# A change to a kernel

A Trainium2 kernel in Tile for eight cores. Each change is traced through the code before it is run; then its result is given, and at the end why.

## The inputs

From the reference program:

~~~python
D_MODEL = 1024
BATCH = 1
SEQ = 1024
DEPTH = 2
D_SSD = 1024
SSD_HEAD_DIM = 64
SSD_HEADS = D_SSD // SSD_HEAD_DIM
SSD_GROUPS = 4
SSD_STATE = 128
D_CONV = 5
CONV_CH = D_SSD + 2 * SSD_GROUPS * SSD_STATE
CHUNK = 128
D_FNO = 512
FNO_GROUPS = 4
FNO_GROUP_DIM = D_FNO // FNO_GROUPS
N_MEM = 256
MEM_HEADS = 4
D_MEM = 512
MEM_HEAD_DIM = D_MEM // MEM_HEADS
N_BRANCH = 3
EPS = 1e-6
IN_SIZES = (D_SSD, CONV_CH, 2 * SSD_HEADS, D_FNO, D_FNO, D_MEM, D_MEM, N_BRANCH * D_MODEL)
D_IN = sum(IN_SIZES)
kernel_name = "hybrid_ssd_fourier_memxattn_encoder"
_drawn_inputs = setup_float32
def setup_float32(seed: int = 0) -> dict:
    key = jax.random.key(0)
    ks = jax.random.split(key, 20)
    nrm = lambda k, shape, fan_in: jax.random.normal(k, shape, jnp.float32) * (fan_in ** -0.5)
    x = jax.random.normal(ks[0], (BATCH, SEQ, D_MODEL), jnp.float32)
    mem = jax.random.normal(ks[1], (BATCH, N_MEM, D_MODEL), jnp.float32)
    norm_g = 1.0 + 0.02 * jax.random.normal(ks[2], (DEPTH, D_MODEL), jnp.float32)
    w_in = nrm(ks[3], (DEPTH, D_MODEL, D_IN), D_MODEL)
    conv_w = nrm(ks[4], (DEPTH, D_CONV, CONV_CH), D_CONV)
    conv_b = 0.02 * jax.random.normal(ks[5], (DEPTH, CONV_CH), jnp.float32)
    dt0 = jnp.exp(jax.random.uniform(ks[6], (DEPTH, 2, SSD_HEADS), jnp.float32,
                                     math.log(1e-3), math.log(1e-1)))
    dt_bias = dt0 + jnp.log(-jnp.expm1(-dt0))
    a_log = jnp.log(jax.random.uniform(ks[7], (DEPTH, 2, SSD_HEADS), jnp.float32, 1.0, 16.0))
    d_skip = 1.0 + 0.1 * jax.random.normal(ks[8], (DEPTH, SSD_HEADS), jnp.float32)
    ssd_norm_g = 1.0 + 0.02 * jax.random.normal(ks[9], (DEPTH, D_SSD), jnp.float32)
    mem_norm_g = 1.0 + 0.02 * jax.random.normal(ks[10], (DEPTH, D_MODEL), jnp.float32)
    w_kv = nrm(ks[11], (DEPTH, D_MODEL, 2 * D_MEM), D_MODEL)
    p_ssd = nrm(ks[12], (DEPTH, D_SSD, D_MODEL), D_SSD)
    p_fno = nrm(ks[13], (DEPTH, D_FNO, D_MODEL), D_FNO)
    p_mem = nrm(ks[14], (DEPTH, D_MEM, D_MODEL), D_MEM)
    w_out = nrm(ks[15], (DEPTH, D_MODEL, D_MODEL), D_MODEL)
    final_g = 1.0 + 0.02 * jax.random.normal(ks[16], (D_MODEL,), jnp.float32)
    return {"x": x, "mem": mem, "norm_g": norm_g, "w_in": w_in, "conv_w": conv_w,
            "conv_b": conv_b, "dt_bias": dt_bias, "a_log": a_log, "d_skip": d_skip,
            "ssd_norm_g": ssd_norm_g, "mem_norm_g": mem_norm_g, "w_kv": w_kv,
            "p_ssd": p_ssd, "p_fno": p_fno, "p_mem": p_mem, "w_out": w_out,
            "final_g": final_g}
def setup_float32(seed=0):
    import zlib
    import numpy as np
    out = dict(_drawn_inputs(seed))
    spreads = {}
    factors = {'ssd_norm_g': 4.065, 'mem_norm_g': 8.0, 'final_g': 2.866}
    for name, (base, spread) in spreads.items():
        noise = np.random.default_rng([zlib.crc32(name.encode()), seed]).standard_normal(out[name].shape)
        drawn = base * np.exp(spread * noise) if base else spread * noise
        out[name] = __import__('jax').numpy.asarray(drawn.astype(out[name].dtype))
    for name, factor in factors.items():
        out[name] = (out[name] * factor).astype(out[name].dtype)
    return out
def setup_inputs():
    return {k: jnp.asarray(v).astype(jnp.bfloat16) for k, v in setup_float32(0).items()}
~~~

## The kernel

This version passes the check below. Parts that the changes do not touch are left out, as marked.

~~~python
import math
import ml_dtypes
import numpy as np
import concourse.bass as bass
from concourse import mybir
from concourse.kernels.custom_comms.mesh import tile_mesh_allgather_device
from concourse.kernels.custom_comms.operand import get_peer_info
from concourse.libnrt import ArmIdentity
AF = mybir.ActivationFunctionType
ALU = mybir.AluOpType
BF = mybir.dt.bfloat16
F32 = mybir.dt.float32
AX = mybir.AxisListType
RG = [list(range(8))]
EPS = 1e-6
def input_shard_spec():
    cores = ("core_a", "core_b", "hbm")
    return {"w_kv": (None, None, cores), "x": (None, cores, None)}
def _consts():
    i = np.arange(128)
    t, s = i[:, None], i[None, :]
    cst = np.concatenate(
# ... lines 23 to 45 left out
_CORES = {a.logical: a.pa for a in (ArmIdentity(k, n=128) for k in range(128))}
def node_core(logical):
    return _CORES[logical]
class Exchange:
    def __init__(self, tc, outs, stream):
        self.outs = outs
        self.cm = tc.collective(replica_groups=RG, shared_outs=outs, sems=len(outs), stream=stream)
        self.cc = self.cm.__enter__()
        self.sems = list(self.cc.sems)
    def send(self, j, src, **pattern):
        inc = self.cc.remote_dma_broadcast_einops(self.outs[j], src, remote_sem=self.sems[j], **pattern)
        self.cc.wait_inc(self.sems[j], inc, acquire=[self.outs[j]])
    def close(self):
        self.cm.__exit__(None, None, None)
GATHER = dict(repeat="R p f -> S p R f")
A2A = dict(rearrange="R P S F -> S P R F")
def kernel(tc, ins, outs):
    nc = tc.nc
    V, S, T, G = nc.vector, nc.scalar, nc.tensor, nc.gpsimd
# ... lines 65 to 71 left out
    x, mem = ins["x"], ins["mem"]
    from contextlib import ExitStack
    with ExitStack() as es:
        cp = es.enter_context(tc.sbuf_pool(name="const", bufs=1))
# ... lines 76 to 81 left out
        def ps32():
            return pp.tile([128, 512], F32, name="ps", tag="ps")
        def ps16():
            return pp.tile([128, 1024], BF, name="psb", tag="ps")
        es.enter_context(tc.manual_schedule(engines={
            mybir.EngineType.PE, mybir.EngineType.Activation, mybir.EngineType.DVE, mybir.EngineType.Pool, mybir.EngineType.SP}))
        x_own = cp.tile([128, 1024], BF, name="x_own")
        nc.sync.dma_start(out=x_own[:], in_=x[0, :, :])
        cst = cp.tile([128, 768], BF, name="cst")
# ... lines 91 to 93 left out
        prg = cp.tile([16, 128], BF, name="prg")
        nc.scalar.dma_start(out=prg[:, :], in_=ins["norm_g"].rearrange("i (k p) -> (i k) p", p=128))
        idf = cp.tile([128, 128], F32, name="idf")
        nc.scalar.dma_start(out=idf[:], in_=idf_d[:, :])
        memx = []
        for b in range(2):
            m = w2.tile([128, 1024], BF, name="memx", tag="cth")
            nc.sync.dma_start(out=m[:], in_=mem[0, b * 128:(b + 1) * 128, :])
            memx.append(m)
        mhalf = cp.tile([128, 4], F32, name="mhalf")
        G.memset(mhalf[:], -0.5)
        warm = w3.tile([128, 4], F32, name="warm", tag="rs_u")
# ... lines 106 to 112 left out
        def bulk_dma(out, in_):
# ... lines 114 to 120 left out
            for e in deps:
                tc.add_manual_dep(
# ... lines 123 to 126 left out
        def load_into(t, o, src):
            kt, n = src.shape[0] // 128, src.shape[1]
            sr = src.rearrange("(k p) n -> p k n", p=128)
            st = max(1, 1024 // n)
            for a in range(0, kt, st):
                b = min(kt, a + st)
                bulk_dma(t[:, o + a:o + b, 0:n], sr[:, a:b, :])
        W = [dict(), dict()]
        def load_ring(i, key):
            wi = w_in[i]
            if key == "wkv":
                t = rp.tile([128, 16, 128], BF, name="ring", tag="ring")
# ... lines 139 to 142 left out
            t = rp.tile([128, 8, 512], BF, name="ring", tag="ring")
# ... lines 144 to 160 left out
        def load_tp(i, key):
            wi = w_in[i]
            if key == "zd":
                t = wp.tile([128, 8, 264], BF, name="wz", tag="wz")
                load_into(t, 0, wi[:, bass.ds(gp * 256, 256)])
                raw = wp.tile([128, 8, 32], BF, name="wdt", tag="wdt")
# ... lines 167 to 173 left out
            else:
                o, n = {"x": (1024 + gp * 256, 256), "b": (2048 + gp * 128, 128), "c": (2560 + gp * 128, 128),
                        "u": (3104 + gp * 128, 128), "zf": (3616 + gp * 128, 128)}[key]
                t = wp.tile([128, 8, n], BF, name="w" + key, tag="w" + key)
                load_into(t, 0, wi[:, bass.ds(o, n)])
            W[i][key] = t
        def sel_dt(i):
            for d in range(2):
                G.tensor_copy(W[i]["zd"][:, :, 256 + 4 * d:260 + 4 * d], W[i]["raw"][:, :, bass.ds(d * 16 + gp * 4, 4)])
        RING = ["g0", "g1", "g2", "g3", "q", "zm", "g4", "g5", "p0", "p1", "s0", "s1", "o0", "o1"]
        RING1 = ["q", "zm", "g0", "g1", "g2", "g3", "g4", "g5"] + RING[8:]
        todo = [(0, k) for k in RING] + [(1, k) for k in RING1]
        def next_ring(n=1):
            for _ in range(n):
                if todo:
                    load_ring(*todo.pop(0))
        dftd = cp.tile([128, 256], BF, name="dftd")
        dftl = cp.tile([128, 4, 1024], BF, name="dftl")
        load_tp(0, "zd")
        gMb = cp.tile([128, 2, 8], BF, name="gMb")
        nc.sync.dma_start(out=gMb[:], in_=ins["mem_norm_g"].rearrange("i (p k) -> p i k", k=8))
        pall = ap.tile([14, 2048], BF, name="pall", tag="cu")
# ... lines 196 to 199 left out
        parm = cp.tile([128, 4], F32, name="parm")
        nc.sync.dma_start(out=parm[:], in_=parm_d[bass.ds(pid, 1), :].broadcast_to([128, 4]))
        par_f, npar_f, sgn_f = parm[:, 0:1], parm[:, 1:2], parm[:, 2:3]
        hp = cp.tile([128, 160], BF, name="hp")
# ... lines 204 to 206 left out
        yin = cp.tile([128, 8, 256], BF, name="yin")
        G.memset(yin[:], 0.0)
        def rms(chunks, engines=None):
            n = len(chunks)
            ss = w3.tile([128, 4], F32, name="ss", tag="ss")
# ... lines 212 to 217 left out
            u = w3.tile([128, 4], F32, name="rs_u", tag="rs_u")
# ... lines 219 to 221 left out
            r = w3.tile([128, 4], F32, name="rs_r", tag="rs_r")
            G.tensor_tensor(out=r[:, 0:1], in0=u[:, n - 1:n], in1=mhalf[:, 0:1], op=ALU.pow)
            return r
        def halves(xc):
            return [(xc[:, c * 512:(c + 1) * 512], 1.0 / 32) for c in range(2)]
        def thirds(xc):
            return [(xc[:, a:b], 1.0 / 32) for a, b in ((0, 512), (512, 768), (768, 1024))]
        last = [None]
        def diag_pair(r):
            dd_ = [w2.tile([128, 128], BF, name=f"dn{j}", tag=f"dn{j}") for j in range(2)]
            V.tensor_scalar(out=dd_[0][:], in0=idf[:], scalar1=r[:, 0:1], scalar2=None, op0=ALU.mult)
            V.scalar_tensor_tensor(out=dd_[1][:], in0=idf[:], scalar=r[:, 0:1], in1=dd_[0][:], op0=ALU.mult, op1=ALU.subtract)
            return dd_
        def transposed_steps(xc, dd_, step=False):
            p = last[0] = [ps32(), ps32()]
            for k in range(8):
                if k > 0:
                    yield
                for j, d in enumerate(dd_):
                    T.matmul(p[k // 4][:, (k % 4) * 128:(k % 4 + 1) * 128], lhsT=xc[:, bass.ds(k, 128, step=8)] if step else xc[:, k * 128:(k + 1) * 128], rhs=d[:],
                             start=(j == 0), stop=(j == len(dd_) - 1))
            yield
        def gscale(out, p, g):
            V.tensor_tensor(out=out[0], in0=p[0][:].rearrange("p (k t) -> p k t", k=4),
                            in1=g[:, 0:4].unsqueeze(2).broadcast_to([128, 4, 128]), op=ALU.mult)
            for k in range(4):
                S.activation(out[1][:, k, :], p[1][:, k * 128:(k + 1) * 128], AF.Copy, scale=g[:, 4 + k:5 + k])
        def open_hall():
            hall = [ap.tile([128, 8, 4, 128], BF, name="hall", tag=f"hall{j}") for j in range(2)]
            return hall, Exchange(tc, [hl[:].rearrange("p r k t -> p r (k t)") for hl in hall], "h")
        def make_hT(xc, i, hx):
# ... lines 253 to 257 left out
            xg = [w3.tile([128, 4, 128], F32, name="xg", tag="t") for j in range(2)]
# ... lines 259 to 263 left out
            hT = ap.tile([128, 8, 128], BF, name="hT", tag="hT")
# ... lines 265 to 268 left out
            ex.close()
            return hT, hall, f
        GT_ = cp.tile([128, 32], F32, name="gT")
        def norm_columns():
            p = ps16()
            T.transpose(p[:, 0:16], prg[:, :], ident[0:16, 0:16])
            V.tensor_copy(GT_[:, 0:16], p[:, 0:16])
        gN = [GT_[:, 0:8], GT_[:, 8:16]]
        gM = [GT_[:, 16:24], GT_[:, 24:32]]
        hx = open_hall()
        hT, hall, fence[0] = make_hT(x_own, 0, hx)
        V.tensor_copy(GT_[:, 16:32], gMb[:].rearrange("p i k -> p (i k)"))
        load_tp(0, "c")
        load_tp(0, "b")
        load_tp(0, "x")
        load_ring(0, "wkv")
        next_ring(1)
        load_tp(0, "u")
        next_ring(1)
        load_tp(0, "dft")
        load_tp(0, "zf")
        next_ring(3)
        kT = cp.tile([128, 4, 512], BF, name="kT")
        vn = cp.tile([128, 2, 4, 2, 128], BF, name="vn")
        mTt = ap.tile([128, 2, 8, 256], BF, name="memT", tag="M")
        mr = [rms(halves(memx[b]), (S, S) if b == 0 else (V, V)) for b in range(2)]
        sel_dt(0)
        mdiag = [diag_pair(r) for r in mr]
        def mem_transpose(b):
            yield from transposed_steps(memx[b], mdiag[b], True)
            for i in range(2):
                gscale([mTt[:, i, 4 * j:4 * j + 4, b * 128:(b + 1) * 128] for j in range(2)], last[0], gM[i])
        own = ap.tile([128, 512], BF, name="kvown", tag="fin")
        kvall = []
        def kv_project():
            p = ps32()
            for i in range(2):
                for k in range(8):
                    T.matmul(p[:, i * 256:(i + 1) * 256], lhsT=W[0]["wkv"][:, i * 8 + k, :], rhs=mTt[:, i, k, :], start=(k == 0), stop=(k == 7))
            V.tensor_copy(own[:], p[:])
            kvall.append(rp.tile([128, 8, 512], BF, name="kvall", tag="ring"))
            tile_mesh_allgather_device(tc, kvall[0][:], own[:], "R p f -> S p R f", replica_groups=RG, stream="f")
        PTt = cp.tile([128, 4, 14], F32, name="PT")
        def load_pt():
            p = ps16()
            for c, o in enumerate([gp * 256, gp * 256 + 128, 1024 + gp * 128, 1536 + gp * 128]):
                T.transpose(p[:, 14 * c:14 * c + 14], pall[:, bass.ds(o, 128)], ident[0:14, 0:14])
            pv = p[:, 0:56].rearrange("p (c e) -> p c e", c=4)
            V.tensor_scalar(out=PTt[:, :, 0:12], in0=pv[:, :, 0:12], scalar1=0.5, scalar2=None, op0=ALU.mult)
            V.tensor_copy(PTt[:, :, 12:14], pv[:, :, 12:14])
        def ssd_g(i, c):
            return PTt[:, c, 12 + i:13 + i]
        def make_dg(i, eng):
            dg = ap.tile([128, 3, 6, 128], BF, name="dg", tag="dg")
            for c in (2, 0, 1):
                for t in range(6):
                    e = 5 * i + t if t < 5 else 10 + i
                    eng.tensor_scalar(out=dg[:, c, t, :], in0=ident, scalar1=PTt[:, c, e:e + 1], scalar2=None, op0=ALU.mult)
            return dg
        dtb, aneg, diagD = [], [], []
        def load_hp():
            for i in range(2):
                b = cp.tile([128, 8], F32, name=f"dtb{i}")
                V.tensor_copy(b[:].rearrange("p (d h) -> p d h", d=2), hp[:, 32 * i:32 * i + 32].rearrange("p (d h) -> p d h", d=2)[:, :, bass.ds(gp * 4, 4)])
                dtb.append(b)
                a = cp.tile([128, 8], F32, name=f"aneg{i}")
                S.activation(a[:].rearrange("p (d h) -> p d h", d=2), hp[:, 64 + 32 * i:96 + 32 * i].rearrange("p (d h) -> p d h", d=2)[:, :, bass.ds(gp * 4, 4)], AF.Exp)
                V.tensor_scalar(out=a[:], in0=a[:], scalar1=-1.0, scalar2=None, op0=ALU.mult)
                aneg.append(a)
                dd = cp.tile([128, 256], BF, name=f"diagD{i}")
                for ct in range(2):
                    V.tensor_tensor(
                        out=dd[:, ct * 128:(ct + 1) * 128].rearrange("p (h c) -> p h c", h=2),
                        in0=ident.rearrange("p (h c) -> p h c", h=2),
                        in1=hp[:, bass.ds(128 + 16 * i + gp * 4 + 2 * ct, 2)].unsqueeze(2).broadcast_to([128, 2, 64]),
                        op=ALU.mult)
                diagD.append(dd)
        dgs = {}
        def kv_finish():
            V.tensor_copy(kT[:], kvall[0][:, 0:4, :])
            for i in range(2):
                p = ps16()
                for h in range(4):
                    for m in range(2):
                        o = (h * 2 + m) * 128
                        T.transpose(p[:, o:o + 128], kvall[0][:, 4 + h, i * 256 + m * 128:i * 256 + (m + 1) * 128], ident)
                S.activation(vn[:, i].rearrange("p h m d -> p (h m d)"), p[:], AF.Copy)
            next_ring(1)
        def mm8(out, lhs, rhs, n=8, k0=0, tot=8):
            for k in range(k0, k0 + n):
                T.matmul(out, lhsT=lhs(k), rhs=rhs(k), start=(k == 0), stop=(k == tot - 1))
        def filler(i, hT, hall, st):
            w = W[i]
            gt = ap.tile([128, 3, 1024], BF, name="gt", tag="gt")
            st["gt"] = gt
            def gate_steps(u):
                b, c = u // 2, u % 2
                p = ps32()
                for k in range(8):
                    T.matmul(p[:], lhsT=hT[:, k, :], rhs=w[f"g{u}"][:, k, :], start=(k == 0), stop=(k == 7))
                    if k < 7:
                        yield
                S.activation(gt[:, b, c * 512:(c + 1) * 512], p[:], AF.Tanh, scale=0.5)
                next_ring()
                yield
            def gate(u):
                for k, _ in enumerate(gate_steps(u)):
                    if k % 4 == 3:
                        yield
            st["gate_steps"] = gate_steps
            def spectrum():
                pv_ = ps32()
                for k in range(8):
                    T.matmul(pv_[:], lhsT=w["u"][:, k, :], rhs=st["hu"][k // 4][:, :, k % 4, :], start=(k == 0), stop=(k == 7))
                    if k == 3:
                        yield
                VT = st["VT"] = ap.tile([128, 512], BF, name="VT", tag="VT")
                S.activation(VT[:], pv_[:], AF.Copy)
                yield "spectrum"
            def fourier():
                VT = st["VT"]
                pzf = ps32()
                mm8(pzf[:], lambda k: w["zf"][:, k, :], lambda k: hall[k // 4][:, :, k % 4, bass.ds(par, 64, step=2)], 4)
                yield
                ABt = ap.tile([128, 4, 256], BF, name="ABt", tag="ABt")
                for a in range(2):
                    p = ps32()
                    for b in range(2):
                        lt = 2 * a + b
                        T.matmul(p[:, b * 256:(b + 1) * 256], lhsT=VT[:, lt * 128:(lt + 1) * 128], rhs=dftd[:], start=True, stop=True)
                    S.activation(ABt[:, 2 * a:2 * a + 2, :].rearrange("p a c -> p (a c)"), p[:], AF.Copy)
                mm8(pzf[:], lambda k: w["zf"][:, k, :], lambda k: hall[k // 4][:, :, k % 4, bass.ds(par, 64, step=2)], 4, 4)
                th = w2.tile([128, 512], F32, name="zfth", tag="cth")
                S.activation(th[:], pzf[:], AF.Tanh, scale=0.5)
                szf = w3.tile([128, 512], F32, name="szf", tag="t")
                V.scalar_tensor_tensor(out=szf[:], in0=th[:], scalar=1.0, in1=pzf[:], op0=ALU.add, op1=ALU.mult)
                yield
                py = ps32()
                n = 0
                for lt in range(4):
                    for b in range(2):
                        T.matmul(py[:], lhsT=ABt[:, lt, b * 128:(b + 1) * 128], rhs=dftl[:, lt, b * 512:(b + 1) * 512], start=(n == 0), stop=(n == 7))
                        n += 1
                    if lt == 1:
                        yield
                def finish():
                    fin = ap.tile([128, 512], BF, name="fin", tag="fin")
                    V.scalar_tensor_tensor(out=fin[:], in0=py[:], scalar=0.5, in1=szf[:], op0=ALU.mult, op1=ALU.mult)
                    st["fx"].send(0, fin[:].rearrange("p (s t) -> p s t", s=8), **A2A)
                    st["fx"].close()
                st["finish"] = finish
                yield "fno"
            def query():
                pq = ps32()
                for h in range(4):
                    mm8(pq[:, h * 128:(h + 1) * 128], lambda k: w["q"][:, k, h * 128:(h + 1) * 128], lambda k: hT[:, k, :])
                    if h == 1:
                        yield
                next_ring()
                qT = ap.tile([128, 512], BF, name="qT", tag="qT")
                S.activation(qT[:], pq[:], AF.Copy)
                qL = ap.tile([128, 512], BF, name="qL", tag="VT")
                V.tensor_tensor(out=qL[:], in0=pq[:], in1=qT[:], op=ALU.subtract)
                yield
                pzm = ps32()
                for h in range(2):
                    mm8(pzm[:, h * 128:(h + 1) * 128], lambda k: w["zm"][:, k, h * 128:(h + 1) * 128], lambda k: hT[:, k, :])
                yield
                mx = ap.tile([128, 4], F32, name="mx", tag="mx")
                sm = ap.tile([128, 4], F32, name="sm", tag="sm")
                Pr = st["Pr"] = ap.tile([128, 4, 256], BF, name="Pr", tag="Pr")
                SC = 128 ** -0.5
                for a in range(2):
                    p = ps32()
                    for b in range(2):
                        h = 2 * a + b
                        T.matmul(p[:, b * 256:(b + 1) * 256], lhsT=qT[:, h * 128:(h + 1) * 128], rhs=kT[:, h, i * 256:(i + 1) * 256], start=True, stop=False)
                        T.matmul(p[:, b * 256:(b + 1) * 256], lhsT=qL[:, h * 128:(h + 1) * 128], rhs=kT[:, h, i * 256:(i + 1) * 256], start=False, stop=True)
                    V.tensor_reduce(out=mx[:, 2 * a:2 * a + 2], in_=p[:].rearrange("p (h m) -> p h m", h=2), axis=AX.X, op=ALU.max)
                    V.tensor_scalar(out=mx[:, 2 * a:2 * a + 2], in0=mx[:, 2 * a:2 * a + 2], scalar1=-SC, scalar2=None, op0=ALU.mult)
                    for b in range(2):
                        h = 2 * a + b
                        S.activation(Pr[:, h, :], p[:, b * 256:(b + 1) * 256], AF.Exp, bias=mx[:, h:h + 1], scale=SC, accum_out=sm[:, h:h + 1])
                V.reciprocal(sm[:], sm[:])
                for h in range(4):
                    V.tensor_scalar(out=Pr[:, h, :], in0=Pr[:, h, :], scalar1=sm[:, h:h + 1], scalar2=None, op0=ALU.mult)
                yield
                for h in range(2, 4):
                    mm8(pzm[:, h * 128:(h + 1) * 128], lambda k: w["zm"][:, k, h * 128:(h + 1) * 128], lambda k: hT[:, k, :])
                next_ring()
                th = w2.tile([128, 512], F32, name="zmth", tag="cth")
                S.activation(th[:], pzm[:], AF.Tanh, scale=0.5)
                szm = st["szm"] = ap.tile([128, 512], F32, name="szm", tag="szm")
                V.scalar_tensor_tensor(out=szm[:], in0=th[:], scalar=1.0, in1=pzm[:], op0=ALU.add, op1=ALU.mult)
                yield
            def turn_probs():
                ppt = ps16()
                for h in range(4):
                    for m in range(2):
                        o = (h * 2 + m) * 128
                        T.transpose(ppt[:, o:o + 128], st["Pr"][:, h, m * 128:(m + 1) * 128], ident)
                PrT = st["PrT"] = ap.tile([128, 8, 128], BF, name="PrT", tag="PrT")
                S.activation(PrT[:].rearrange("p a t -> p (a t)"), ppt[:], AF.Copy)
                yield
            def values():
                pym = ps32()
                for h in range(4):
                    for m in range(2):
                        T.matmul(pym[:, h * 128:(h + 1) * 128], lhsT=vn[:, i, h, m, :], rhs=st["PrT"][:, 2 * h + m, :], start=(m == 0), stop=(m == 1))
                ymT = st["ymT"] = ap.tile([128, 512], BF, name="ymT", tag="ymT")
                V.scalar_tensor_tensor(out=ymT[:], in0=pym[:], scalar=0.5, in1=st["szm"][:], op0=ALU.mult, op1=ALU.mult)
                yield
            def branches():
                t1 = []
                for c in range(2):
                    cs = slice(c * 512, (c + 1) * 512)
                    pm_ = ps32()
                    mm8(pm_[:], lambda k: st["ymT"][:, k * 128:(k + 1) * 128], lambda k: w[f"p{c}"][:, k, :], 4, 0, 4)
                    a1 = w2.tile([128, 512], F32, name="t1", tag="t1")
                    V.scalar_tensor_tensor(out=a1[:], in0=gt[:, 2, cs], scalar=1.0, in1=pm_[:], op0=ALU.add, op1=ALU.mult)
                    t1.append(a1)
                    yield
                for c in range(2):
                    cs = slice(c * 512, (c + 1) * 512)
                    pf_ = ps32()
                    mm8(pf_[:], lambda k: st["yf"][:, k].rearrange("p j q -> p (j q)"), lambda k: w[f"p{c}"][:, 4 + k, :], 4, 0, 4)
                    next_ring()
                    a2 = w3.tile([128, 512], F32, name="t2", tag="t")
                    V.scalar_tensor_tensor(out=a2[:], in0=gt[:, 1, cs], scalar=1.0, in1=pf_[:], op0=ALU.add, op1=ALU.mult)
                    G.tensor_tensor(out=t1[c][:], in0=t1[c][:], in1=a2[:], op=ALU.add)
                    yield
                st["t1"] = t1
            def regroup():
                yf = st["yf"] = ap.tile([128, 4, 64, 2], BF, name="yf", tag="yf")
                G.tensor_copy(yf[:], st["fout"][:].rearrange("p (g q) j -> p g j q", q=2))
            if i == 0:
                yield from spectrum()
                yield from gate(0)
                yield from gate(1)
                yield from fourier()
                load_tp(1, "u")
                load_tp(1, "zf")
                kv_finish()
                yield
                yield from gate(2)
                yield from gate(3)
                regroup()
                yield from query()
                yield from gate(4)
                yield from turn_probs()
                yield from gate(5)
                yield from values()
            else:
                yield from query()
                yield "hall"
                yield from turn_probs()
                yield from values()
                yield from spectrum()
                yield from gate(0)
                yield from gate(1)
                yield from fourier()
                for u in (2, 3, 4, 5):
                    yield from gate(u)
                regroup()
            yield from branches()
        def layer(i, xc, hT, hall):
            w = W[i]
            st = {}
            fill = filler(i, hT, hall, st)
            def F(n):
                for _ in range(n):
                    if next(fill, "end") == "end":
                        return
            def Fto(mark):
                while True:
                    r = next(fill, "end")
                    if r == mark or r == "end":
                        return
            def hc(z, k):
                return hall[k // 4][:, bass.ds(par * 4 + z, 1), k % 4, :].rearrange("p a t -> p (a t)")
            if i == 1:
                Fto("hall")
            halo = ap.tile([128, 8, 4], BF, name="halo", tag="halo")
            zs = ap.tile([128, 4, 256], BF, name="zs", tag="zs")
            dtr = ap.tile([128, 4, 8], F32, name="dtr", tag="dtr")
            if i == 0:
                for _ in mem_transpose(0):
                    pass
                load_pt()
                load_hp()
            if i == 1:
                dgs[i] = make_dg(i, V)
            def prepare():
                for j in range(2):
                    V.tensor_scalar(out=halo[:, 4 * j:4 * j + 4, 0:2], in0=hall[j][:, 3, :, 126:128], scalar1=par_f, scalar2=None, op0=ALU.mult)
                    V.tensor_scalar(out=halo[:, 4 * j:4 * j + 4, 2:4], in0=hall[j][:, 4, :, 0:2], scalar1=npar_f, scalar2=None, op0=ALU.mult)
                if i == 0:
                    dgs[i] = make_dg(i, V)
                st["hu"] = [ap.tile([128, 4, 4, 128], BF, name="hu", tag=("Xd", "ag4")[j]) for j in range(2)]
                for j in range(2):
                    for a in (0, 2):
                        S.activation(st["hu"][j][:, a:a + 2], hall[j][:, 4 + a:6 + a], AF.Copy, scale=sgn_f)
                butterfly(0)
                if i == 1:
                    butterfly(1)
            def butterfly(j):
                t = st["hu"][j]
                for a in (0, 2):
                    V.tensor_tensor(out=t[:, a:a + 2], in0=t[:, a:a + 2], in1=hall[j][:, a:a + 2], op=ALU.add)
            u = ap.tile([128, 4, 516], BF, name="cu", tag="cu")
            wcols = [lambda k: w["x"][:, k, 0:128], lambda k: w["x"][:, k, 128:256], lambda k: w["b"][:, k, :], lambda k: w["c"][:, k, :]]
            def conv_steps(c):
                p = ps32()
                for k in range(8):
                    T.matmul(p[:], lhsT=wcols[c](k), rhs=hall[k // 4][:, bass.ds(par * 4, 4), k % 4, :], start=(k == 0), stop=(k == 7))
                    if k < 7:
                        yield
                S.activation(u[:, c, 2:514], p[:], AF.Copy)
                yield
            def conv_mm(c):
                for _ in conv_steps(c):
                    pass
            pz = [ps32() for z in range(4)]
            def beside():
                if i == 0:
                    yield from mem_transpose(1)
                    for _ in range(11):
                        yield
                    yield from conv_steps(3)
                    yield from conv_steps(2)
                else:
                    both = [conv_steps(c) for c in (3, 2, 0, 1)]
                    for half in range(2):
                        for g in both:
                            for _ in range(4):
                                next(g)
                                yield
            side = beside()
            for half in range(2):
                if half == 1:
                    prepare()
                    dg = dgs[i]
                for z in range(4):
                    for k in range(4 * half, 4 * half + 4):
                        next(side)
                        T.matmul(pz[z][:, 0:264], lhsT=hc(z, k), rhs=w["zd"][:, k, :], start=(k == 0), stop=(k == 7))
                    if half == 1:
                        V.tensor_tensor(out=dtr[:, z, :], in0=pz[z][:, 256:264], in1=dtb[i][:], op=ALU.add)
            def gate_z(z):
                th = w2.tile([128, 256], F32, name="zth", tag="zth")
                S.activation(th[:], pz[z][:, 0:256], AF.Tanh, scale=0.5)
                V.scalar_tensor_tensor(out=zs[:, z, :], in0=th[:], scalar=1.0, in1=pz[z][:, 0:256], op0=ALU.add, op1=ALU.mult)
            dtv = dtr[:].rearrange("p z e -> p (z e)")
            ab = ap.tile([128, 32], F32, name="dtab", tag="dtab")
            V.scalar_tensor_tensor(out=ab[:], in0=dtv, scalar=-1.0, in1=dtv, op0=ALU.mult, op1=ALU.min)
            S.activation(ab[:], ab[:], AF.Exp)
            S.activation(ab[:], ab[:], AF.Ln, bias=1.0)
            dtt = ap.tile([128, 4, 8], F32, name="dtt", tag="dtt")
            V.scalar_tensor_tensor(out=dtt[:].rearrange("p z e -> p (z e)"), in0=dtv, scalar=0.0, in1=ab[:], op0=ALU.max, op1=ALU.add)
            Ab = ap.tile([128, 4, 8], BF, name="Ab", tag="Ab")
            V.tensor_tensor(out=Ab[:], in0=dtt[:], in1=aneg[i][:].unsqueeze(1).broadcast_to([128, 4, 8]), op=ALU.mult)
            Ar = ap.tile([128, 4, 8], F32, name="Ar", tag="Ar")
            V.tensor_copy(Ar[:], Ab[:])
            if i == 0:
                butterfly(1)
            for z in range(4):
                gate_z(z)
            for _ in side:
                pass
            if i == 0:
                load_tp(1, "zd")
            xT = [None] * 4
            def conv_tap(c):
                p = ps32()
                for t in range(6):
                    T.matmul(p[:], lhsT=dg[:, c, t, :], rhs=(u[:, c, t:t + 512] if t < 5 else ONES.unsqueeze(1).broadcast_to([128, 4, 128])),
                             start=(t == 0), stop=(t == 5))
                th = w2.tile([128, 512], F32, name="cth", tag="cth")
                S.activation(th[:], p[:], AF.Tanh)
                o = ap.tile([128, 512], BF, name=f"xT{c}", tag=f"xT{c}")
                V.scalar_tensor_tensor(out=o[:], in0=th[:], scalar=1.0, in1=p[:], op0=ALU.add, op1=ALU.mult)
                xT[c] = o
            def conv_pool(c):
                wt = lambda e: PTt[:, c, e:e + 1].broadcast_to([128, 512])
                acc = ap.tile([128, 512], F32, name="pacc", tag="Pst")
                tmp = ap.tile([128, 512], F32, name="ptap", tag="Xs")
                G.tensor_tensor(out=acc[:], in0=u[:, c, 0:512], in1=wt(5 * i), op=ALU.mult)
                for t in range(1, 5):
                    G.tensor_tensor(out=tmp[:], in0=u[:, c, t:t + 512], in1=wt(5 * i + t), op=ALU.mult)
                    G.tensor_tensor(out=acc[:], in0=acc[:], in1=tmp[:], op=ALU.add)
                return acc
            def conv_pool_end(c, acc):
                b = PTt[:, c, 10 + i:11 + i]
                th = w2.tile([128, 512], F32, name="cth", tag="cth")
                S.activation(th[:], acc[:], AF.Tanh, bias=b)
                S.activation(acc[:], acc[:], AF.Identity, bias=b)
                o = ap.tile([128, 512], BF, name=f"xT{c}", tag=f"xT{c}")
                V.scalar_tensor_tensor(out=o[:], in0=th[:], scalar=1.0, in1=acc[:], op0=ALU.add, op1=ALU.mult)
                xT[c] = o
            ph = ps32()
            for c in range(4):
                mm8(ph[:, c * 4:(c + 1) * 4], wcols[c], lambda k: halo[:, k, :])
            phv = ph[:, 0:16].rearrange("p (c e) -> p c e", c=4)
            V.tensor_copy(u[:, :, 0:2], phv[:, :, 0:2])
            V.tensor_copy(u[:, :, 514:516], phv[:, :, 2:4])
            acc3 = conv_pool(3)
            if i == 0:
                conv_mm(0)
                conv_mm(1)
                kv_project()
            else:
                Fto("spectrum")
            pc = ps32()
            Abf = Ab[:].rearrange("p z e -> p (z e)")
            T.matmul(pc[:, 0:32], lhsT=LE, rhs=Abf, start=True, stop=True)
            T.matmul(pc[:, 32:64], lhsT=GE, rhs=Abf, start=True, stop=True)
            T.matmul(pc[:, 64:96], lhsT=ONES, rhs=Abf, start=True, stop=True)
            for m in range(3):
                T.matmul(pc[:, 96:108 - 4 * m], lhsT=ONES, rhs=Ab[:, 1 + m:4, 0:4], start=(m == 0), stop=(m == 2))
            for m in range(3):
                T.matmul(pc[:, 108 + 4 * m:120], lhsT=ONES, rhs=Ab[:, 0:3 - m, 4:8], start=(m == 0), stop=(m == 2))
            ecs = ap.tile([128, 3, 4, 8], F32, name="ecs", tag="ecs")
            S.activation(ecs[:].rearrange("p a z e -> p (a z e)"), pc[:, 0:96], AF.Exp)
            cde = ap.tile([128, 4, 4], F32, name="cde", tag="cde")
            cdb = ap.tile([128, 4, 4], F32, name="cdb", tag="cdb")
            V.memset(cde[:, 3, :], 1.0)
            V.memset(cdb[:, 0, :], 1.0)
            S.activation(cde[:, 0:3, :].rearrange("p z h -> p (z h)"), pc[:, 96:108], AF.Exp)
            S.activation(cdb[:, 1:4, :].rearrange("p z h -> p (z h)"), pc[:, 108:120], AF.Exp)
            cd = ap.tile([128, 4, 8], F32, name="cd", tag="cd")
            G.tensor_copy(cd[:, :, 0:4], ecs[:, 2, :, 0:4])
            for k in range(4):
                G.tensor_copy(cd[:, k, 4:8], ecs[:, 2, 3 - k, 4:8])
            eoff = ap.tile([128, 4, 2, 4], F32, name="eoff", tag="eoff")
            G.tensor_copy(eoff[:, :, 0, :], ecs[:, 0, :, 0:4])
            G.tensor_copy(eoff[:, :, 1, :], ecs[:, 1, :, 4:8])
            def seg_rd(z, d):
                tri = (LE, GE)[d]
                rd = w3.tile([128, 4, 128], BF, name="rd", tag="rd")
                for h in range(4):
                    V.tensor_scalar(out=rd[:, h, :], in0=tri, scalar1=Ar[:, z, 4 * d + h:4 * d + h + 1], scalar2=None, op0=ALU.mult)
                return rd
            def seg_mm(z, d, rd):
                p = ps32()
                T.matmul(p[:], lhsT=(GT, LT)[d], rhs=rd[:].rearrange("p h l -> p (h l)"), start=True, stop=True)
                S.activation(E[:, z, d].rearrange("p h l -> p (h l)"), p[:], AF.Exp)
            def rds(z):
                return [seg_rd(z, d) for d in range(2)]
            def seg(z, rd):
                for d in range(2):
                    seg_mm(z, d, rd[d])
            rd = rds(0)
            wfb = ap.tile([128, 2, 4, 4], F32, name="wfb", tag="dec")
            V.scalar_tensor_tensor(out=wfb[:, 0], in0=cde[:], scalar=npar_f, in1=dtt[:, :, 0:4], op0=ALU.mult, op1=ALU.mult)
            V.scalar_tensor_tensor(out=wfb[:, 1], in0=cdb[:], scalar=par_f, in1=dtt[:, :, 4:8], op0=ALU.mult, op1=ALU.mult)
            conv_tap(2)
            E = ap.tile([128, 4, 2, 4, 128], BF, name="E", tag="M")
            seg(0, rd)
            rd = rds(1)
            conv_tap(0)
            seg(1, rd)
            if i == 0:
                load_tp(1, "b")
                load_tp(1, "x")
                load_tp(1, "c")
            rd = rds(2)
            conv_tap(1)
            seg(2, rd)
            BT = xT[2]
            Bn = ap.tile([128, 4, 128], BF, name="Bn", tag="Bn")
            pb = ps16()
            for z in range(4):
                T.transpose(pb[:, z * 128:(z + 1) * 128], BT[:, z * 128:(z + 1) * 128], ident)
            S.activation(Bn[:].rearrange("p z n -> p (z n)"), pb[:, 0:512], AF.Copy)
            rd = rds(3)
            if i == 0:
                Fto("spectrum")
            else:
                F(2)
            px = ps16()
            for z in range(4):
                for ct in range(2):
                    T.transpose(px[:, z * 256 + ct * 128:z * 256 + (ct + 1) * 128], xT[ct][:, z * 128:(z + 1) * 128], ident)
            Xb = ap.tile([128, 4, 4, 64], BF, name="Xb", tag="mg")
            V.tensor_copy(Xb[:].rearrange("p z h c -> p (z h c)"), px[:])
            seg(3, rd)
            stall = ap.tile([128, 8, 256], BF, name="stall", tag="ag4")
            sx = Exchange(tc, [stall[:]], "s")
            Xe = ap.tile([128, 4, 256], BF, name="Xe", tag="mT")
            wse = ap.tile([128, 2, 4, 4], F32, name="wse", tag="wse")
            pst = ps32()
            def to_end(a, b):
                V.tensor_tensor(out=wse[:, 0, a:b], in0=wfb[:, 0, a:b], in1=E[:, a:b, 0, :, 127], op=ALU.mult)
                V.tensor_tensor(out=wse[:, 1, a:b], in0=wfb[:, 1, a:b], in1=E[:, a:b, 1, :, 0], op=ALU.mult)
                V.tensor_tensor(out=wse[:, 0, a:b], in0=wse[:, 0, a:b], in1=wse[:, 1, a:b], op=ALU.add)
                V.tensor_tensor(out=Xe[:, a:b].rearrange("p z (h c) -> p z h c", h=4), in0=Xb[:, a:b],
                                in1=wse[:, 0, a:b].unsqueeze(3).broadcast_to([128, b - a, 4, 64]), op=ALU.mult)
            to_end(0, 3)
            to_end(3, 4)
            wsv = ap.tile([128, 4, 8], F32, name="wsv", tag="wsv")
            V.tensor_tensor(out=wsv[:, :, 0:4], in0=dtt[:, :, 0:4], in1=E[:, :, 0, :, 127], op=ALU.mult)
            V.tensor_tensor(out=wsv[:, :, 4:8], in0=dtt[:, :, 4:8], in1=E[:, :, 1, :, 0], op=ALU.mult)
            conv_pool_end(3, acc3)
            CT = xT[3]
            F(2)
            Xd = ap.tile([128, 4, 2, 256], BF, name="Xd", tag="Xd")
            def spread_x(d):
                G.tensor_tensor(out=Xd[:, :, d, :].rearrange("p z (h c) -> p z h c", h=4), in0=Xb[:],
                                in1=dtt[:, :, 4 * d:4 * d + 4].unsqueeze(3).broadcast_to([128, 4, 4, 64]), op=ALU.mult)
            spread_x(0)
            for z in range(4):
                T.matmul(pst[:, 0:256], lhsT=Bn[:, z, :], rhs=Xe[:, z, :], start=(z == 0), stop=(z == 3))
            sto = ap.tile([128, 256], BF, name="sto", tag="sto")
            S.activation(sto[:], pst[:, 0:256], AF.Copy)
            sx.send(0, sto[:], **GATHER)
            sx.close()
            fout = ap.tile([128, 8, 64], BF, name="fout", tag="fout")
            st["fout"] = fout
            st["fx"] = Exchange(tc, [fout[:]], "f")
            spread_x(1)
            F(1)
            M = E
            pcb = ps32()
            for z in range(4):
                sl = slice(z * 128, (z + 1) * 128)
                T.matmul(pcb[:, sl], lhsT=BT[:, sl], rhs=CT[:, sl], start=True, stop=True)
            cbm = ap.tile([128, 4, 2, 128], BF, name="cbm", tag="cbm")
            V.tensor_tensor(out=cbm[:], in0=pcb[:].rearrange("p (z l) -> p z l", z=4).unsqueeze(2).broadcast_to([128, 4, 2, 128]),
                            in1=MASK2.unsqueeze(1).broadcast_to([128, 4, 2, 128]), op=ALU.mult)
            Xs = ap.tile([128, 4, 2, 256], BF, name="Xs", tag="Xs")
            for d in range(2):
                zr = slice(0, 3) if d == 0 else slice(1, 4)
                V.tensor_tensor(out=Xs[:, zr, d, :].rearrange("p z (h c) -> p z h c", h=4), in0=Xb[:, zr],
                                in1=wsv[:, zr, 4 * d:4 * d + 4].unsqueeze(3).broadcast_to([128, 3, 4, 64]), op=ALU.mult)
            F(3)
            for z, eng in ((1, G), (2, G), (3, V), (0, G)):
                for d in range(2):
                    eng.tensor_tensor(out=M[:, z, d], in0=E[:, z, d], in1=cbm[:, z, d, :].unsqueeze(1).broadcast_to([128, 4, 128]), op=ALU.mult)
            pch = []
            for k in range(3):
                p = ps32()
                T.matmul(p[:, 0:256], lhsT=Bn[:, k, :], rhs=Xs[:, k, 0, :], start=True, stop=True)
                T.matmul(p[:, 256:512], lhsT=Bn[:, 3 - k, :], rhs=Xs[:, 3 - k, 1, :], start=True, stop=True)
                pch.append(p)
            P = ap.tile([128, 4, 8, 64], BF, name="Pst", tag="Pst")
# ... lines 814 to 822 left out
            def pyd(z):
                j = 0 if z in (1, 2) else 1
                n = pairs[j].index(z)
                return pyd2[j][:, n * 256:(n + 1) * 256]
            def local(z):
                sl = slice(z * 128, (z + 1) * 128)
                o = pyd(z)
                for h in range(4):
                    hs = slice(h * 64, (h + 1) * 64)
                    T.matmul(o[:, hs], lhsT=xT[h // 2][:, sl], rhs=diagD[i][:, hs], start=(h == 0 and z in (1, 0)), stop=False, skip_group_check=True)
                    for d in range(2):
                        T.matmul(o[:, hs], lhsT=M[:, z, d, h, :], rhs=Xd[:, z, d, hs], start=False, stop=False, skip_group_check=True)
            ssq = ap.tile([128, 4], F32, name="ssq", tag="ssq")
            tg = ap.tile([128, 4, 256], BF, name="tg", tag="Xs")
            yos, rst, ptr = {}, {}, {}
            def off(z):
                sl = slice(z * 128, (z + 1) * 128)
                pyo = ps32()
                T.matmul(pyo[:, 0:256], lhsT=CT[:, sl], rhs=P[:, z, 0:4, :], start=True, stop=True)
                T.matmul(pyo[:, 256:512], lhsT=CT[:, sl], rhs=P[:, 3 - z, 4:8, :], start=True, stop=True)
                yos[z] = ap.tile([128, 8, 64], BF, name="yo", tag=f"yo{z}")
                ev = eoff[:, z].rearrange("p d h -> p (d h)")
                if z == 3:
                    for e in range(8):
                        S.activation(yos[z][:, e, :], pyo[:, e * 64:(e + 1) * 64], AF.Copy, scale=ev[:, e:e + 1])
                else:
                    V.tensor_tensor(out=yos[z][:], in0=pyo[:].rearrange("p (e c) -> p e c", e=8), in1=ev.unsqueeze(2).broadcast_to([128, 8, 64]), op=ALU.mult)
            def join(j):
                for n, z in enumerate(pairs[j]):
                    T.matmul(pyd(z), lhsT=ident, rhs=yos[z][:, 0:4, :], start=False, stop=False, skip_group_check=True)
                    T.matmul(pyd(z), lhsT=ident, rhs=yos[z][:, 4:8, :], start=False, stop=(n == 1), skip_group_check=True)
                V.tensor_tensor(out=tg[:, zsl[j], :], in0=zs[:, zsl[j], :], in1=pyd2[j][:].rearrange("p (z e) -> p z e", z=2), op=ALU.mult)
                junk = ps32()
                for n, z in enumerate(pairs[j]):
                    S.activation(junk[:, n * 256:(n + 1) * 256], tg[:, z, :], AF.Square, scale=1.0 / 16, accum_out=ssq[:, 2 * j + n:2 * j + n + 1])
                q = w3.tile([128, 4], F32, name="rs_u", tag="rs_u")
                G.tensor_scalar(out=q[:, 0:2], in0=ssq[:, 2 * j:2 * j + 2], scalar1=4 * EPS, scalar2=None, op0=ALU.add)
                rst[j] = w3.tile([128, 4], F32, name="rs_r", tag="rs_r")
                G.tensor_tensor(out=rst[j][:, 0:2], in0=q[:, 0:2], in1=mhalf[:, 0:2], op=ALU.pow)
            def turn_y(j):
                ptr[j] = ps16()
                for n, z in enumerate(pairs[j]):
                    for ct in range(2):
                        o = (2 * ct + n) * 128
                        T.transpose(ptr[j][:, o:o + 128], tg[:, z, ct * 128:(ct + 1) * 128], ident)
            def scale_y(j):
                pr = ps32()
                for n in range(2):
                    T.matmul(pr[:, n * 128:(n + 1) * 128], lhsT=rst[j][:, n:n + 1].broadcast_to([128, 128]), rhs=idf[:], start=True, stop=True)
                slots = bass.ds(par * 4 + 1, 2) if j == 0 else bass.ds(par * 4, 2, step=3)
                rb = w2.tile([128, 256], F32, name="rb", tag="zth")
                S.activation(rb[:], pr[:, 0:256], AF.Copy)
                for ct in range(2):
                    V.scalar_tensor_tensor(out=yin[:, slots, ct * 128:(ct + 1) * 128], in0=ptr[j][:, ct * 256:(ct + 1) * 256].rearrange("p (n t) -> p n t", n=2),
                                           scalar=ssd_g(i, ct), in1=rb[:].rearrange("p (n t) -> p n t", n=2), op0=ALU.mult, op1=ALU.mult)
# ... lines 878 to 894 left out
            yout = ap.tile([128, 8, 256], BF, name="yout", tag="ag4")
# ... lines 896 to 906 left out
            if i == 1:
                oall = [ap.tile([128, 8, 512], BF, name="oall", tag=f"hall{c}") for c in range(2)]
# ... lines 909 to 911 left out
            def ys(k):
                return yout[:, bass.ds(2 * (k // 2) + pid // 4, 1), (k % 2) * 128:(k % 2 + 1) * 128].rearrange("p a t -> p (a t)")
            if i == 0:
                hx.append(open_hall())
            else:
                hx.append((oall, Exchange(tc, [o[:] for o in oall], "o")))
                fg.append(ap.tile([128, 1024], BF, name="fg", tag="Xd"))
                nc.sync.dma_start(out=fg[0][:], in_=ins["final_g"][:].partition_broadcast(128))
            mg = ap.tile([128, 1024], BF, name="mg", tag="mg")
            mT = ap.tile([128, 8, 128], BF, name="mT", tag="mT")
            po = []
            def merge(c, ps_):
                cs = slice(c * 512, (c + 1) * 512)
                t0 = w3.tile([128, 512], F32, name="t0", tag="t")
                V.scalar_tensor_tensor(out=t0[:], in0=st["gt"][:, 0, cs], scalar=1.0, in1=ps_[:], op0=ALU.add, op1=ALU.mult)
                V.tensor_tensor(out=mg[:, cs], in0=t0[:], in1=t1[c][:], op=ALU.add)
            def turn(half):
                p = ps16()
                for k in range(4):
                    T.transpose(p[:, k * 128:(k + 1) * 128], mg[:, half * 512 + k * 128:half * 512 + (k + 1) * 128], ident)
                S.activation(mT[:, 4 * half:4 * half + 4, :].rearrange("p k t -> p (k t)"), p[:, 0:512], AF.Copy)
            ps0 = ps32()
            mm8(ps0[:], ys, lambda k: w["s0"][:, k, :])
# ... lines 935 to 943 left out
            def project(j, ks):
                p, a, b = po[j]
                for k in ks:
                    T.matmul(p[:, 0:b - a], lhsT=mT[:, k, :], rhs=w[f"o{a // 512}"][:, k, a % 512:a % 512 + b - a], start=(k == 0), stop=(k == 7))
# ... lines 948 to 959 left out
        xres = cp.tile([128, 1024], F32, name="xres")
        xc = layer(0, x_own, hT, hall)
        hT, hall, _ = make_hT(xc, 1, hx[0])
# ... lines 963 to 965 left out
        xf = [w3.tile([128, 512], F32, name="xf", tag="t") for c in range(2)]
# ... lines 967 to 969 left out
        fo = ap.tile([128, 1024], BF, name="fo", tag="mg")
# ... lines 971 to 994 left out
~~~

## The check

Each version is built for the chip and then run in the instruction-level simulator with its race detector on. The run must end, and the outputs must be finite and agree with the reference within bounds. A version can fail by a data race, a semaphore race, a deadlock, NaN or inf, wrong values, a read of memory that it has not written, or a refusal by the build. The simulator fills memory that was never written with NaN and refuses most reads of bytes that still belong to an earlier tile. Tile gives a tile its slot at its first write; tiles of one tag take their slots in the order in which the code first writes them, while other ready work may be reordered; a deadlock over slots is found when the kernel is built.

## Change 1, to the kernel above

~~~diff
--- before.py
+++ after.py
@@ -467,6 +467,8 @@
                     for m in range(2):
                         o = (h * 2 + m) * 128
                         T.transpose(ppt[:, o:o + 128], st["Pr"][:, h, m * 128:(m + 1) * 128], ident)
+                    if h < 3:
+                        yield
                 PrT = st["PrT"] = ap.tile([128, 8, 128], BF, name="PrT", tag="PrT")
                 S.activation(PrT[:].rearrange("p a t -> p (a t)"), ppt[:], AF.Copy)
                 yield
@@ -515,7 +517,9 @@
                 regroup()
                 yield from query()
                 yield from gate(4)
-                yield from turn_probs()
+                for _ in turn_probs():
+                    pass
+                yield
                 yield from gate(5)
                 yield from values()
             else:
@@ -597,12 +601,17 @@
                     yield from conv_steps(3)
                     yield from conv_steps(2)
                 else:
-                    both = [conv_steps(c) for c in (3, 2, 0, 1)]
+                    most = [conv_steps(c) for c in (3, 2, 0)]
                     for half in range(2):
-                        for g in both:
+                        for g in most:
                             for _ in range(4):
                                 next(g)
                                 yield
+                        if half == 0:
+                            for _ in range(4):
+                                F(1)
+                                yield
+                    yield from conv_steps(1)
             side = beside()
             for half in range(2):
                 if half == 1:
~~~

### Trace

1. The hunks, in order.
 - Hunk 1, `turn_probs`: adds `if h < 3: yield` after each head's two transposes into `ppt` (tag "ps", one bank). PrT still follows h=3.
 - Hunk 2, layer 0's filler: `yield from turn_probs()` becomes a full drain plus one `yield`.
 - Hunk 3, `beside()` for i=1: three interleaved convolutions (3, 2, 0). In the first half four `F(1)` calls take the place of conv 1, and `conv_steps(1)` comes whole at the end. It touches the "ps" banks, `u[:, 1, 2:514]`, `ppt`, `PrT` and the position in `fill`.

2. Hunk 1, yield count. With h = 0, 1, 2 the generator yields after each pair of transposes. With h=3 there is no yield in the loop; PrT is allocated, `S.activation(PrT..., ppt[:], AF.Copy)` is issued, and the last `yield` follows. That makes 4 yields where there was 1. All eight transposes still precede the activation in program order: offsets o = 0, 128, ..., 896 cover 1024 bf16, which is 2 KiB, one bank. The shapes are unchanged.

3. Hunk 2. Does layer 0's filler keep its step count, on which `F(n)` and later `Fto` placements depend? The old `turn_probs` gave one yield. The new form drains all four inside one resumption and then yields once. The instructions emitted in that resumption are the same ones in the same order, so layer 0 comes out identical.

4. Hunk 3, does `next(side)` ever raise StopIteration? `for z in range(4)` with four k per half calls `next(side)` 16 times per half, 32 in all. `conv_steps` yields 7 times inside its loop and once after the activation, 8 in total.
 - First half: `most` gives 3·4 = 12 yields, then 4 after `F(1)`, so 16.
 - Second half: 12 more from `most`, with 4 `next(g)` per generator, reaching exactly its 8th yield; no generator is over-run.
 - `yield from conv_steps(1)` offers 8, of which the loop takes 4.
 The total offered is 36 against 32 taken. `for _ in side: pass` takes the last 4, so matmuls k=4..7 of conv 1 and its copy are issued there.

5. What do the four `F(1)` calls run? In layer 1, `Fto("hall")` leaves `fill` suspended at `yield "hall"`, after all of `query()`. The next statement is `yield from turn_probs()`. F(1) number 1 gives head 0, numbers 2 and 3 give heads 1 and 2, and number 4 gives head 3 plus PrT. No call returns "end". Later `Fto("spectrum")` resumes past the last yield, runs `values()` and then `spectrum()`, and stops at the mark. From there on `F(2)`, `F(1)` and `F(3)` find the same position as before. `side` and `fill` are distinct generators, so neither is re-entered while running.

6. Who writes `st["Pr"]` before the transposes? `query()` sets it; S writes its exponentials and V scales by `sm`, all emitted during `Fto("hall")`, before `dgs[1] = make_dg(i, V)`. The dependency PE after V is a plain tile dependency that Tile turns into a wait. `values()` reads `st["PrT"]` after F number 4 set it. PrT's earlier tile was read in layer 0's `values()`, long before.

7. Banks, half 0. Order of first writes in layer 1: c3, pz0 (z=0), c2, pz1 (z=1), c0, pz2 (z=2), then ppt, pz3 (z=3). That is 8 tiles. The passing form opened c3, pz0, c2, pz1, c0, pz2, c1, pz3 in the same places, all eight live at the half boundary, so the tag has 8 slots, which are the 8 PSUM banks. Can ppt find its slot? It takes the place of c1, whose slot was available then, and query's tiles are evacuated by S and V instructions emitted earlier.

8. Banks, half 1. conv 3 finishes in z=0 and `S.activation(u[:, 3, 2:514], ...)` releases its bank; c2 in z=1 and c0 in z=2. ppt was released by the PrT copy emitted in half 0. The ninth tile, c1, is first written in z=3. Could PE hang on it? Whether it inherits c3's bank or another freed one, its release is an S copy that waits only on PE work already queued. Ahead of that copy, S holds the PrT copy (waiting on transposes already queued) and the `hu` copies of `hall`, which wait on the gathers. Neither needs c1. No cycle forms.

9. The next tile, `ph`, is written after `side` is drained. If it takes pz0's bank, that is released by `gate_z(0)`: S Tanh, then V `scalar_tensor_tensor`, both emitted before the drain and needing only pz0 complete. `gate_z(z)` for the others likewise precedes. The S copy of conv 1 comes after the four gate Tanhs; those wait on pz and on "zth" slots that V releases, and V's work waits on nothing from conv 1.

10. Interleaved accumulation. c1's group is open beside pz3's, and ppt's transposes sit between pz3's k=0..3 matmuls. A start flag clears bits over its own 2 KiB bank, as the Trainium skill's PSUM page states, and these are separate tiles in separate banks; a transpose likewise clears only its own bank. pz3 and c0's partial sums survive.

11. Does every reader of `u[:, 1]` come later? The conv 1 copy writes columns 2..513 during the drain, before `ph`; V writes the halo columns 0:2 and 514:516 afterwards. The first reader is `conv_tap(1)`, well after `rd = rds(2)`. The 8 matmuls use hall[0] for k<4 and hall[1] for k≥4, both acquired by then. `conv_pool(3)` reads channel block 3, still finished in half 1.

12. Does the PE order create a wait between cores? The moved transposes stand behind pz matmuls that wait for hall[0]. The gathers were sent in make_hT (partly left out) before the layer, and nothing a peer must send for them depends on this core's PrT. The `hu` tiles on "Xd" and "ag4" are untouched by the move, and `spectrum()` still follows `prepare()` in emission.

13. Weighing. No new operand, size or tag appears. The riskiest new access is c1's late tile taking a ninth "ps" slot; it closes on `S.activation(u[:, c, 2:514], p[:], AF.Copy)` for c=3 being emitted before it, with no dependence on c1. The yield arithmetic, 16 per half, also closes. The forecast is that the version passes.

Verdict before the run: it passes the check (chance of passing: 94 in 100).

### Result

The version passed the check.

## Why change 1 passed

A near version deadlocked:

~~~text
concourse.bass_interp.DeadlockException: Deadlock detected!
Tile ring_1902 (needed by I-1903, InstDMACopy from kernel.py::114) is waiting for a slot of tag 'ring' (without tag= or offset=, a tile's tag is its name) of pool 'ring' (bufs=6); all of that tag's slots are held by ring_1318, ring_1341, ring_1382, ring_1387, ring_1468, ring_1536.
Tile psb_1608 (needed by I-1609, InstMatmult from kernel.py::469) is waiting for a slot of tag 'ps' of pool 'ps' (bufs=8); all of that tag's slots are held by ps_1568, ps_1569, ps_1570, ps_1571, ps_1572, ps_1581, ps_1590, ps_1599.
If the tiles on a line above must be live at the same time, raise bufs= for their tag or give some of them another tag.
[cut]
~~~

From that version to this one:

~~~diff
--- before.py
+++ after.py
@@ -468,4 +468,6 @@
                         o = (h * 2 + m) * 128
                         T.transpose(ppt[:, o:o + 128], st["Pr"][:, h, m * 128:(m + 1) * 128], ident)
+                    if h < 3:
+                        yield
                 PrT = st["PrT"] = ap.tile([128, 8, 128], BF, name="PrT", tag="PrT")
                 S.activation(PrT[:].rearrange("p a t -> p (a t)"), ppt[:], AF.Copy)
@@ -516,5 +518,7 @@
                 yield from query()
                 yield from gate(4)
-                yield from turn_probs()
+                for _ in turn_probs():
+                    pass
+                yield
                 yield from gate(5)
                 yield from values()
@@ -598,15 +602,18 @@
                     yield from conv_steps(2)
                 else:
-                    both = [conv_steps(c) for c in (3, 2, 0, 1)]
+                    most = [conv_steps(c) for c in (3, 2, 0)]
                     for half in range(2):
-                        for g in both:
+                        for g in most:
                             for _ in range(4):
                                 next(g)
                                 yield
+                        if half == 0:
+                            for _ in range(4):
+                                F(1)
+                                yield
+                    yield from conv_steps(1)
             side = beside()
             for half in range(2):
                 if half == 1:
-                    if i == 1:
-                        F(1)
                     prepare()
                     dg = dgs[i]
~~~

The place most open to failure is the eight-slot tag "ps", where `ppt` and `pz` and the convolution tiles meet.

In the near version `both` opened four convolution tiles, and the four `pz` tiles were open too: eight half-accumulated groups at the half boundary. Then `if i == 1: F(1)` ran `turn_probs` whole, and its first transpose needed a ninth tile. The message shows this: `psb_1608`, needed by `I-1609`, a `T.transpose`, waits while eight `ps` tiles hold all of bufs=8. Their numbers fit the four `pz` tiles (1568 to 1571, made together in one list) and the four convolution tiles (1572, 1581, 1590 and 1599, nine apart: one tile, then four convolution and four `pz` matmuls). Their releases need matmuls that stand later on PE, hence a cycle. The `ring_1902` wait is likely a consequence.

Here `most` holds three convolutions, and the transposes run in half 0 in conv 1's former place, so at most eight tiles are live: three convolutions, four `pz`, `ppt`. `ppt` is freed by `S.activation(PrT[:]...)`, emitted before half 1. Conv 1 first opens in z=3 of half 1, after the copies for convs 3, 2 and 0 have been emitted. The rule, slots given at first write in code order with bufs=8, comes from the text of the check and the message.

On a chip. No chip run of this version is shown, and a pass in the simulator leaves that open.

The trace in hindsight. The forecast was right. Steps 7 and 8 decided it: eight first writes by the half boundary, `ppt` in conv 1's old place, conv 1 as the ninth tile after c3's copy. Step 4's recount holds: 16 `next(side)` per half, 32 taken, 36 offered, 4 drained.

Step 13 is false in "c1's late tile taking a ninth "ps" slot": the tag has bufs=8, so conv 1 is the ninth tile and reuses a released slot. Step 11 says that `conv_tap(1)` comes "well after `rd = rds(2)`"; it is the very next statement, though still after conv 1's copy. Step 9's "needing only pz0 complete" leaves out queue order: the gate instructions stand behind `dtr` and `ab` work that needs all four `pz`, and pz3's last matmul stands behind conv 1's first four on PE. All of these are emitted before `ph`, so its conclusion holds.

Step 7 inferred eight slots from the passing code; the message confirms bufs=8. Step 12 rested partly on the left-out lines of `make_hT`. The pass settles in the simulator the doubts on bank release and exchange order.

To carry over. When a generator is moved between half-finished accumulation groups under `manual_schedule`, count the PSUM tiles of its tag live at its first write against bufs, and, where no slot is free, check that the release it waits for depends only on instructions emitted earlier.
